# A change to a kernel

A Trainium2 kernel in Tile. Each change is traced through the code before it is run; then its result is given, and at the end why.

## The inputs

From the reference program:

~~~python
D_MODEL = 1024
BATCH = 1
SEQ = 2048
DEPTH = 1
DN_HEADS = 8
DN_HEAD_DIM = 128
DN_WIDTH = DN_HEADS * DN_HEAD_DIM
DN_CONV = 3
DN_CHUNK = 64
HY_WIDTH = 1024
HY_CONV = 3
HY_POS_DIM = 33
HY_FILTER_HIDDEN = 64
HY_MIN_DECAY = 3.07
HY_MAX_DECAY = 15.35
NORM_EPS = 1e-6
IN_SIZES = (3 * DN_WIDTH, DN_WIDTH, 2 * DN_HEADS, 2 * DN_HEADS,
            3 * HY_WIDTH, HY_WIDTH, 2 * D_MODEL)
IN_WIDTH = 4 * DN_WIDTH + 4 * DN_HEADS + 4 * HY_WIDTH + 2 * D_MODEL
kernel_name = "hybrid_gdn_hyena_parallel_encoder"
_drawn_inputs = setup_inputs
def setup_inputs(seed: int = 0) -> dict:
    key = jax.random.key(seed)
    ks = jax.random.split(key, 24)
    f32 = jnp.float32
    nrm = lambda k, shape, scale: jax.random.normal(k, shape, f32) * scale
    Dp = DEPTH
    x = jax.random.normal(ks[0], (BATCH, SEQ, D_MODEL), f32)
    norm_in_w = 1.0 + nrm(ks[1], (Dp, D_MODEL), 0.02)
    w_in = nrm(ks[2], (Dp, D_MODEL, IN_WIDTH), D_MODEL ** -0.5)
    dn_conv_w = nrm(ks[3], (Dp, DN_CONV, 3 * DN_WIDTH), DN_CONV ** -0.5)
    dn_a_log = jnp.log(jax.random.uniform(ks[4], (Dp, 2, DN_HEADS), f32, 1.0, 16.0))
    dt = jnp.exp(jax.random.uniform(ks[5], (Dp, 2, DN_HEADS), f32, math.log(1e-3), math.log(1e-1)))
    dn_dt_bias = dt + jnp.log(-jnp.expm1(-dt))
    dn_norm_w = 1.0 + nrm(ks[6], (Dp, DN_HEAD_DIM), 0.02)
    hy_conv_w = nrm(ks[7], (Dp, HY_CONV, 3 * HY_WIDTH), HY_CONV ** -0.5)
    hy_w1 = nrm(ks[8], (Dp, HY_POS_DIM, HY_FILTER_HIDDEN), HY_POS_DIM ** -0.5)
    hy_b1 = nrm(ks[9], (Dp, HY_FILTER_HIDDEN), 0.02)
    hy_w2 = nrm(ks[10], (Dp, HY_FILTER_HIDDEN, HY_FILTER_HIDDEN), HY_FILTER_HIDDEN ** -0.5)
    hy_b2 = nrm(ks[11], (Dp, HY_FILTER_HIDDEN), 0.02)
    hy_w3 = nrm(ks[12], (Dp, HY_FILTER_HIDDEN, 2 * HY_WIDTH), 0.1 * HY_FILTER_HIDDEN ** -0.5)
    hy_freq = 1.0 + nrm(ks[13], (Dp, HY_FILTER_HIDDEN), 0.02)
    base_decay = jnp.log(jnp.linspace(HY_MIN_DECAY, HY_MAX_DECAY, HY_WIDTH, dtype=f32))
    hy_log_decay = jnp.tile(base_decay, 2)[None, :] + nrm(ks[14], (Dp, 2 * HY_WIDTH), 0.05)
    hy_bias = nrm(ks[15], (Dp, HY_WIDTH), 0.1)
    w_dn_out = nrm(ks[16], (Dp, DN_WIDTH, D_MODEL), DN_WIDTH ** -0.5)
    w_hy_out = nrm(ks[17], (Dp, HY_WIDTH, D_MODEL), HY_WIDTH ** -0.5)
    w_out = nrm(ks[18], (Dp, D_MODEL, D_MODEL), D_MODEL ** -0.5)
    norm_out_w = 1.0 + nrm(ks[19], (D_MODEL,), 0.02)
    return {"x": x, "norm_in_w": norm_in_w, "w_in": w_in, "dn_conv_w": dn_conv_w,
            "dn_a_log": dn_a_log, "dn_dt_bias": dn_dt_bias, "dn_norm_w": dn_norm_w,
            "hy_conv_w": hy_conv_w, "hy_w1": hy_w1, "hy_b1": hy_b1, "hy_w2": hy_w2,
            "hy_b2": hy_b2, "hy_w3": hy_w3, "hy_freq": hy_freq, "hy_log_decay": hy_log_decay,
            "hy_bias": hy_bias, "w_dn_out": w_dn_out, "w_hy_out": w_hy_out, "w_out": w_out,
            "norm_out_w": norm_out_w}
def setup_inputs(seed=0):
    import zlib
    import numpy as np
    out = dict(_drawn_inputs(seed))
    spreads = {}
    factors = {'norm_in_w': 3.9,
     'dn_norm_w': 64.0,
     'hy_b1': 7.012,
     'hy_b2': 6.454,
     'hy_freq': 8.0,
     'norm_out_w': 8.045,
     'dn_a_log': 3.807,
     'dn_dt_bias': 2.7}
    for name, (base, spread) in spreads.items():
        noise = np.random.default_rng([zlib.crc32(name.encode()), seed]).standard_normal(out[name].shape)
        drawn = base * np.exp(spread * noise) if base else spread * noise
        out[name] = __import__('jax').numpy.asarray(drawn.astype(out[name].dtype))
    for name, factor in factors.items():
        out[name] = (out[name] * factor).astype(out[name].dtype)
    return out
~~~

## The kernel

This version passes the check below. Parts that the changes do not touch are left out, as marked.

~~~python
import math
from contextlib import ExitStack
from functools import partial
import numpy as np
import concourse.bacc as _bacc
import concourse.bass as bass
import concourse.tile as _tile
from concourse import mybir
from concourse.bass_utils import run_bass_kernel_spmd as _run
F32 = mybir.dt.float32
F32R = mybir.dt.float32r
AF = mybir.ActivationFunctionType
ALU = mybir.AluOpType
AX = mybir.AxisListType
PSUM = bass.MemoryType.PSUM
DRAM = bass.MemoryType.DRAM
L = 2048
D = 1024
H = 8
# ... lines 20 to 27 stand in the diff
    h = ((u + 0x7FF + ((u >> 12) & 1)) & np.uint32(0xFFFFF000)).view(np.float32)
    return [h, v - h]
def _fft_consts():
# ... lines 31 to 44 left out
    mi = np.zeros((32, 2, 64, 64, 2))
# ... lines 46 to 102 left out
    w3 = g(hy_w3)[0]
# ... lines 104 to 125 left out
def many(g, n):
    for i, _ in enumerate(g):
        if i % n == n - 1:
            yield
def pace(g, n, m):
    k = 0
    for i, _ in enumerate(g):
# ... lines 133 to 135 left out
class Ring:
    def __init__(self, pool, n, shape, dt, name):
        self.t = [pool.tile(shape, dt, name=f"{name}{i}") for i in range(n)]
        self.i = 0
    def next(self):
        t = self.t[self.i % len(self.t)]
        self.i += 1
        return t
class K:
    def __init__(self, nc, tc, A, out):
        self.nc, self.tc, self.A, self.out = nc, tc, A, out
        self.filler = iter(())
        self.later = []
    def load(self, out, in_):
        self.nc.sync.dma_start(out=out, in_=in_)
    def store(self, out, in_):
        self.nc.sync.dma_start(out=out, in_=in_)
    def split(self, h, l, src, eng_h=None, eng_l=None):
        nc = self.nc
        if eng_h == "act":
            nc.scalar.activation(h, src, AF.Copy)
        else:
            (eng_h or nc.vector).tensor_copy(h, src)
        (eng_l or nc.gpsimd).tensor_tensor(l, src, h.bitcast(F32), op=ALU.subtract)
    def mm3(self, ps, ah, al, bh, bl, first=True, last=True):
        nc = self.nc
        nc.tensor.matmul(ps, lhsT=ah, rhs=bh, start=first, stop=False)
        nc.tensor.matmul(ps, lhsT=ah, rhs=bl, start=False, stop=False)
        nc.tensor.matmul(ps, lhsT=al, rhs=bh, start=False, stop=last)
    def consts(self, pool, dram):
        nc, A = self.nc, self.A
        t = pool.tile([128, 6, 128], F32, name="masks")
        self.load(t, A["masks"])
        self.ms = [t[:, 0], t[:, 2]]
# ... lines 170 to 175 stand in the diff
        nc = self.nc
        P, N = y.shape
        k = pool.tile([P, N], F32, name="rk", tag=f"rk{P}")
# ... lines 179 to 188 left out
    def filt_hidden(self, pp, hd_dram):
        nc, tc, A = self.nc, self.tc, self.A
        N = 256
        with tc.tile_pool(name="fh", bufs=1, side="right") as cp:
# ... lines 193 to 206 left out
            for ck in range(L * 2 // N + 1):
# ... lines 208 to 216 left out
                if prev is not None:
                    p2 = pp.tile([128, N], F32, name="p2", tag="fb")
                    nc.tensor.matmul(p2, lhsT=w2, rhs=prev, start=True, stop=True)
                    y2 = cp.tile([128, N], F32, name="y2")
# ... lines 221 to 224 left out
                    for d in range(2):
                        ps_, cs = slice(64 * d, 64 * d + 64), slice(32 * d, 32 * d + 32)
# ... lines 227 to 232 left out
    def filt_taps(self, pp, hd_dram, rk_dram):
        nc, tc, A = self.nc, self.tc, self.A
        N = 256
        with tc.tile_pool(name="ft", bufs=1, side="right") as cp:
# ... lines 237 to 242 left out
            self.split(fkh, fkl, fk)
            prev = None
            for i in range(4 * 32 + 1):
                if i < 4 * 32:
# ... lines 247 to 253 stand in the diff
                        self.split(w3h, w3l, w3)
                        ld = cp.tile([128, N], F32, name="ld")
                        for r in range(4):
                            self.load(ld[32 * r:32 * r + 32], A["ld"][r % 2:r % 2 + 1, cs].broadcast_to([32, N]))
                        nc.scalar.activation(ld, ld, AF.Exp)
                    hd = cp.tile([128, 128], F32, name="hd", bufs=2)
                    self.load(hd, hd_dram[:, 128 * p:128 * p + 128])
                    hh = cp.tile([128, 128], F32R, name="hh", bufs=2)
                    hl = cp.tile([128, 128], F32R, name="hl", bufs=2)
# ... lines 263 to 274 stand in the diff
                    fl = cp.tile([128, N], F32R, name="fl", bufs=2)
                    self.split(fh, fl, f)
                if prev is not None:
# ... lines 278 to 284 stand in the diff
                    prev = (p, cs, fh, fl)
                yield
    def filt_freq(self, pp, rk_dram, kf_dram):
# ... lines 288 to 301 stand in the diff
                    h = cp.tile([128, N], F32R, name="h")
                    l = cp.tile([128, N], F32R, name="l")
# ... lines 304 to 310 stand in the diff
                    self.store(kf_dram[qs, :, qcs], ev)
                if i < 4 * 32:
                    prev = (s, cs, m, h, l)
                yield
    def conv_freq(self, pp, ru_dram, kf_dram, r2_dram):
        nc, tc, A = self.nc, self.tc, self.A
        sl = lambda t: t.rearrange("a (b s) c -> (a b) s c", s=32)
        ru, r2 = sl(ru_dram), sl(r2_dram)
        lo, hi = slice(0, 64), slice(64, 128)
        with tc.tile_pool(name="cf", bufs=2) as cp:
            prev = None
            for i in range(65):
                if i < 64:
                    s, c = i // 2, i % 2
                    cs = slice(512 * c, 512 * c + 512)
                    T = lambda n, dt=F32, b=1: cp.tile([128, 512], dt, name=n, bufs=b)
# ... lines 327 to 329 left out
                    raw = T("raw", b=2)
# ... lines 331 to 336 left out
                    else:
                        nc.gpsimd.memset(kk[:, 1], 0.0)
                        self.load(kk[lo, 0], kf_dram[s, lo, cs])
                        self.load(kk[64:65, 0], kf_dram[s, 64:65, cs])
                        self.load(kk[65:128, 0], kf_dram[s, 1:64, cs])
                        self.load(kk[1:64, 1], kf_dram[s, 65:128, cs])
                        self.load(kk[65:128, 1], kf_dram[s, 65:128, cs])
                    h, l = T("h", F32R, 3), T("l", F32R, 3)
# ... lines 345 to 351 stand in the diff
                    nc.gpsimd.tensor_tensor(y2, y2, kk[:, 1], op=ALU.mult)
                    nc.gpsimd.tensor_tensor(y, y, y2, op=ALU.add)
                    yh, yl = T("h", F32R, 3), T("l", F32R, 3)
                    self.split(yh, yl, y, eng_h="act", eng_l=nc.vector)
                if prev is not None:
# ... lines 357 to 363 stand in the diff
                    prev = (s, cs, m, yh, yl)
                yield
    def conv_back(self, pp, r2_dram, xz_dram, yg_dram):
        nc, tc, A = self.nc, self.tc, self.A
        with tc.tile_pool(name="cb", bufs=1) as cp:
            fi = cp.tile([128, 64], F32, name="fi")
            self.load(fi, A["fi"])
            for cb in range(8):
                xz = cp.tile([128, L], F32, name="xz")
                self.load(xz, xz_dram[cb])
# ... lines 374 to 380 stand in the diff
                        nc.tensor.matmul(ps[:, j], lhsT=r[:, j], rhs=fi, start=True, stop=True)
                    nc.vector.tensor_tensor(v(y), ps.rearrange("p a (u n) -> p (a u) n", n=32), v(xz), op=ALU.mult)
                    if g == 3:
                        self.store(yg_dram[cb], y)
                    yield
    def prep_h(self, xp, pp, nw, q):
        nc, A = self.nc, self.A
        ts_ = slice(256 * q, 256 * q + 256)
        S = [128, 4, 256]
# ... lines 390 to 399 left out
        ps = pp.tile([128, 256], F32, name="ss")
# ... lines 401 to 403 left out
        nc.scalar.activation(rb, ps, AF.Sqrt, scale=1.0 / D, bias=self.eps)
        nc.vector.reciprocal(rb, rb)
        for i in range(2):
            ks = slice(4 * i, 4 * i + 4)
# ... lines 408 to 411 left out
    def start(self, sz_dram):
        tc, A = self.tc, self.A
        with tc.tile_pool(name="x", bufs=1, side="right") as xp, tc.tile_pool(name="xw", bufs=4, side="right") as wp, \
                tc.tile_pool(name="xpp", bufs=2, space=PSUM) as pp, tc.tile_pool(name="xpj", bufs=3, space=PSUM) as pj:
# ... lines 416 to 418 left out
            for q in range(4):
# ... lines 420 to 423 left out
                if q < 2:
                    w.append(self.load_w(wp, A["wb"][24 + 2 * q + 1]))
                if q:
                    for h in range(4):
                        self.z_out(xp, h, q - 1, self.proj(pj, w[h], q - 1), sz_dram)
            for h in range(4):
# ... lines 430 to 447 stand in the diff
        ts_ = slice(512 * q, 512 * q + 512)
        for k in range(8):
            self.mm3(ps, w[0][:, k], w[1][:, k], self.hh[:, k, ts_], self.hl[:, k, ts_], k == 0, k == 7)
            if k in (2, 5, 7):
                next(self.filler, None)
# ... lines 453 to 459 left out
        nc.scalar.activation(out, ps, AF.Copy, scale=cw[:, 1:2])
# ... lines 461 to 472 left out
    def quarters(self, wp, pp, pool, src, cw, tag, done, w=None):
# ... lines 474 to 485 left out
    def hyena_in(self, wp, pp, tp, ru_dram, xz_dram):
        nc, tc, A = self.nc, self.tc, self.A
        cw = self.chy
        with tc.tile_pool(name="hy", bufs=1) as hp:
# ... lines 490 to 518 left out
                    pt = tp.tile([128, 4, 128], F32, name="pt")
# ... lines 520 to 524 left out
                    pt = tp.tile([128, 4, 128], F32, name="pt")
                    for j in range(4):
                        nc.tensor.matmul(pt[:, j], lhsT=fau[:, j % 2], rhs=ut[g // 2][:, 2 * (g % 2) + j // 2], start=True, stop=True)
                    ev = hp.tile([128, 4, 128], F32, name="ev", bufs=2)
# ... lines 529 to 557 left out
    def gates_in(self, pp, tp):
        nc, tc, A = self.nc, self.tc, self.A
        with tc.tile_pool(name="ba", bufs=2, side="right") as dp:
            raw = dp.tile([128, 8, 32], F32, name="baw", bufs=1)
# ... lines 562 to 567 left out
            for q in range(4):
                ps = pp.tile([64, 512], F32, name="pjb", tag="pj")
                for k in range(8):
                    for i, h in enumerate((self.hh, self.hl)):
# ... lines 572 to 574 left out
                bt = dp.tile([64, 512], F32, name="bt")
                nc.scalar.activation(bt, ps, AF.Copy)
# ... lines 577 to 588 stand in the diff
        with tc.tile_pool(name="di", bufs=2) as dp:
            def sums(h, j, sq, q):
                ps = tp.tile([128, 4], F32, name="pss", tag="pt")
                for c in range(4):
                    nc.tensor.matmul(ps[:, c:c + 1], lhsT=sq[:, 128 * c:128 * c + 128], rhs=self.ones[:, 0:1], start=True, stop=True)
# ... lines 594 to 596 left out
            def turn(h, r, q):
# ... lines 598 to 600 left out
                v = dp.tile([128, 4, 128], F32, name="sq")
                nc.vector.tensor_tensor(v, ps, self.kn[:, h, 4 * q:4 * q + 4].rearrange("p (a b) -> p a b", b=1).broadcast_to([128, 4, 128]), op=ALU.mult)
                put(h, 1, q, v)
                if q == 3:
                    ready(h)
# ... lines 606 to 615 stand in the diff
                put(h, (2, 0)[j], q, r.rearrange("p (c t) -> p c t", c=4))
                sq = dp.tile([128, 512], F32, name="sq")
                nc.gpsimd.tensor_tensor(sq, r, r, op=ALU.mult)
                self.later.append(partial(sums, h, j, sq, q))
            for h in range(H):
# ... lines 621 to 628 left out
    def gates_out(self, wp, pp, gt_dram):
        nc, tc, A = self.nc, self.tc, self.A
        with tc.tile_pool(name="go", bufs=2) as dp:
            for b in range(16):
                w = self.load_w(wp, A["wb"][64 + b])
                for q in range(4):
                    ps = self.proj(pp, w, q)
                    th = dp.tile([128, 512], F32, name="th")
                    nc.scalar.activation(th, ps, AF.Tanh, scale=0.5)
                    self.store(gt_dram[b, :, 512 * q:512 * q + 512], th)
    def gates_small(self, dp, pba):
        nc, A = self.nc, self.A
        V = nc.vector
        S = [128, NCH, 16]
# ... lines 643 to 647 left out
        nc.scalar.activation(e, e, AF.Exp, scale=-1.0)
# ... lines 649 to 652 left out
        V.tensor_tensor(self.beta, m, r, op=ALU.mult)
# ... lines 654 to 661 left out
        nc.scalar.activation(e, e, AF.Exp, scale=-1.0)
# ... lines 663 to 676 left out
        nc, A = self.nc, self.A
# ... lines 678 to 686 left out
    def delta_scalars(self, pool):
        S = [128, NCH, 16]
        self.mhalf = pool.tile([128, NCH], F32, name="mhalf")
# ... lines 690 to 696 stand in the diff
    def key_scalars(self, pool, h, j):
        nc = self.nc
        s = self.ss[:, j, h]
        nc.vector.tensor_scalar(s, s, EPS, None, op0=ALU.add)
# ... lines 701 to 703 left out
        rk = pool.tile([128, NCH], F32, name="rk")
        nc.vector.reciprocal(rk, s)
# ... lines 706 to 712 stand in the diff
        for g in range(4):
            cs = slice(4 * g, 4 * g + 4)
            col = lambda t, d: t[:, cs, 8 * d + h:8 * d + h + 1].broadcast_to(S4)
            kq, pk = [], []
            for n, i in (("ka", 0), ("qa", 2)):
                t = P.tile(S4, F32, name=n)
                self.load(t, kvq[h][cs, :, i].rearrange("c p t -> p c t"))
                kq.append(t)
            yield
            for r, n in enumerate("ab"):
                t = pp.tile(S4, F32, name="pk" + n, tag="f" + n)
                for j in range(4):
# ... lines 725 to 731 stand in the diff
                nc.tensor.matmul(pd, lhsT=self.ms[d], rhs=gm, start=True, stop=True)
                e = gm
                nc.scalar.activation(e, pd, AF.Exp)
                o = P.tile(S4, F32, name="co")
                nc.gpsimd.tensor_tensor(o, e, col(self.an, d), op=ALU.mult)
# ... lines 737 to 758 stand in the diff
            n = 31 - j
            t = P.tile([128, 240], F32, name="tm")
            tv = t[:, :n * j].rearrange("p (a b) -> p a b", b=j)
            nc.vector.tensor_tensor(tv, x[:, j + 1:, j:j + 1].broadcast_to([128, n, j]),
                                    x[:, j:j + 1, :j].broadcast_to([128, n, j]), op=ALU.mult)
            nc.vector.tensor_tensor(x[:, j + 1:, :j], x[:, j + 1:, :j], tv, op=ALU.add)
            if j % 3 == 0:
                yield
        nc.gpsimd.affine_select(x, x, pattern=[[1, 32], [-1, 32]], compare_op=ALU.is_gt, fill=0.0,
                                base=0, channel_multiplier=0)
# ... lines 769 to 847 stand in the diff
            for d in range(2):
                h, c = at(n, d)
                a = P.tile([128, 3, 128], F32, name=f"kvq{d}", bufs=3)
                self.load(a, kvq[h][c])
                b = P.tile([128, 2, 128], F32, name=f"ep{d}", bufs=3)
# ... lines 853 to 862 left out
        def finish(h, g, o, msq):
            cs = slice(4 * g, 4 * g + 4)
# ... lines 865 to 871 left out
            ps = pp.tile([128, 4, 128], F32, name="tr", tag="tr")
# ... lines 873 to 952 left out
        for _ in fin:
            pass
    def evac(self, o, i):
        self.ne = getattr(self, "ne", 0) + 1
        if self.ne % 2:
            self.nc.scalar.activation(o, i, AF.Copy)
        else:
# ... lines 960 to 970 stand in the diff
        N = ts_.stop - ts_.start
        r = []
        for cb in range(8):
            f = rp.tile([128, N], F32, name="rf", bufs=2)
            self.load(f, src[cb, :, ts_])
# ... lines 976 to 980 left out
    def dn_out(self, w, pp, og_dram, gt_dram, mh_dram):
        nc, tc = self.nc, self.tc
        with tc.tile_pool(name="ro", bufs=2) as rp:
            yield
            for q in range(4):
                ts_ = slice(512 * q, 512 * q + 512)
                r = self.rows(rp, og_dram, ts_, 10)
                for b in range(8):
                    gt = rp.tile([128, 512], F32, name="gt")
# ... lines 990 to 997 stand in the diff
            for _ in self.filler:
                pass
    def hy_out(self, wy, wo, pp, yg_dram, gt_dram, mh_dram):
        nc, tc, A = self.nc, self.tc, self.A
        N = 256
        with tc.tile_pool(name="rh", bufs=2) as rp:
            nw = rp.tile([128, D], F32, name="now", bufs=1)
            self.load(nw, A["nout"].broadcast_to([128, D]))
            def last(t, mh, ml):
                ts_ = slice(128 * t, 128 * t + 128)
                os_ = slice(128 * (t % 2), 128 * (t % 2) + 128)
                x = rp.tile([128, D], F32, name="x")
                self.load(x, A["x"][ts_])
                sq = rp.tile([128, 2], F32, name="sq")
                for c in range(2):
# ... lines 1013 to 1020 stand in the diff
                r = rp.tile([128, 1], F32, name="r")
                nc.vector.tensor_tensor(r, sq[:, 0:1], sq[:, 1:2], op=ALU.add)
                nc.scalar.activation(r, r, AF.Sqrt, scale=1.0 / D, bias=self.eps)
# ... lines 1024 to 1027 left out
            for e in range(L // N + 1):
                if e < L // N:
                    ts_ = slice(N * e, N * e + N)
                    r = self.rows(rp, yg_dram, ts_, 10)
                    mh = rp.tile([128, 8, N], F32R, name="mh")
                    ml = rp.tile([128, 8, N], F32R, name="ml")
                    for b in range(8):
                        gt = rp.tile([128, N], F32, name="gt")
# ... lines 1036 to 1044 stand in the diff
                if prev:
                    for t in range(2):
                        last(2 * (e - 1) + t, *prev)
                prev = (mh, ml)
    def run(self):
        nc, tc, A = self.nc, self.tc, self.A
        with tc.tile_pool(name="dr", bufs=1, space=DRAM) as dr, tc.tile_pool(name="c", bufs=1) as cp:
            T = lambda n, *s: dr.tile(list(s), F32, name=n)
            ru, rk, r2 = T("ru", 32, 128, D), T("rk", 32, 128, D), T("r2", 32, 128, D)
# ... lines 1054 to 1063 stand in the diff
            with ExitStack() as right:
                with tc.tile_pool(name="hT", bufs=1) as hp:
                    self.hh = hp.tile([128, 8, L], F32R, name="hh")
                    self.hl = hp.tile([128, 8, L], F32R, name="hl")
# ... lines 1068 to 1074 stand in the diff
                                    yield from self.filt_freq(fp, rk, kf)
                                self.filler = pace(filter1(), 3, 4)
                                self.hyena_in(wp, pp, tp, ru, xz)
                                for _ in self.filler:
                                    pass
                            self.delta_scalars(right.enter_context(tc.tile_pool(name="sc", bufs=1, side="right", **rt)))
# ... lines 1081 to 1087 stand in the diff
                        P = right.enter_context(tc.tile_pool(name="ch", bufs=1, side="right", **rt))
                        cps = right.enter_context(tc.tile_pool(name="chp", bufs=1, space=PSUM, **rt))
                        self.filler = many(self.chain(P, cps, kvq, ep, sz, og), 2)
                        self.gates_out(wp, pp, gt)
                        for _ in self.filler:
# ... lines 1093 to 1100 stand in the diff
                    g = self.dn_out(w, pp, og, gt[0:8], mh)
                    next(g)
                    self.filler = conv()
# ... lines 1104 to 1110 stand in the diff
def kernel(**inputs):
    arrays = {**_arrange(**inputs), **_consts()}
    nc = _bacc.Bacc("TRN2", target_bir_lowering=False, num_devices=1)
    A = {n: nc.dram_tensor(f"in_{n}", list(a.shape), mybir.dt.from_np(a.dtype), kind="ExternalInput").ap()
# ... lines 1115 to 1120 left out
~~~

## The check

Each version is built for the chip and then run in the instruction-level simulator with its race detector on. The run must end, and the outputs must be finite and agree with the reference within bounds. A version can fail by a data race, a semaphore race, a deadlock, NaN or inf, wrong values, a read of memory that it has not written, or a refusal by the build. The simulator fills memory that was never written with NaN and refuses most reads of bytes that still belong to an earlier tile. Tile gives a tile its slot at its first write; tiles of one tag take their slots in the order in which the code first writes them, while other ready work may be reordered; a deadlock over slots is found when the kernel is built.

## Change 1, to the kernel above

~~~diff
--- before.py
+++ after.py
@@ -20,8 +20,8 @@
 NCH = 16
 EPS = 1e-6
 TWO_PI = 2.0 * math.pi
-CBLK = [[(slice(0, 64), slice(32, 128)), (slice(64, 96), slice(96, 128))],
-        [(slice(64, 128), slice(0, 96)), (slice(32, 64), slice(0, 32))]]
+PAIRS = [((0, 1), (2, 3)), ((1, 0), (3, 2))]
+HALF = (slice(0, 64), slice(64, 128))
 def _split(v):
     v = np.asarray(v, np.float32)
     u = v.view(np.uint32)
@@ -170,6 +170,8 @@
         self.mi = [t[:, 1], t[:, 3]]
         self.ones = t[:, 4]
         self.ident = t[:, 5]
+        self.fold = pool.tile([128, 64], F32, name="fold")
+        nc.vector.tensor_tensor(self.fold, self.ident[:, :64], self.ident[:, 64:], op=ALU.add)
         self.eps = pool.tile([128, 1], F32, name="eps")
         nc.vector.memset(self.eps, EPS)
     def sin(self, pool, y):
@@ -247,7 +249,7 @@
                     c, p = i // 32, i % 32
                     cs = slice(N * c, N * c + N)
                     if p == 0:
-                        w3 = cp.tile([128, N], F32, name="w3", tag="f")
+                        w3 = cp.tile([128, N], F32, name="w3", tag="f", bufs=2)
                         self.load(w3, A["w3"][:, cs])
                         w3h = cp.tile([128, N], F32R, name="w3h")
                         w3l = cp.tile([128, N], F32R, name="w3l")
@@ -263,12 +265,12 @@
                     self.split(hh, hl, hd)
                     pf = pp.tile([128, N], F32, name="pf", tag="fa")
                     self.mm3(pf, hh, hl, w3h, w3l)
-                    wn = cp.tile([128, N], F32, name="wn")
+                    wn = cp.tile([128, N], F32, name="wn", bufs=2)
                     nc.scalar.activation(wn, ld, AF.Exp, scale=tn[:, p:p + 1])
-                    f = cp.tile([128, N], F32, name="f")
+                    f = cp.tile([128, N], F32, name="f", bufs=2)
                     nc.vector.tensor_tensor(f, pf, wn, op=ALU.mult)
                     if p == 0:
-                        hb = cp.tile([1, N], F32, name="hb", tag="wn")
+                        hb = cp.tile([1, N], F32, name="hb", tag="wn", bufs=2)
                         self.load(hb, A["hb"][:, cs])
                         nc.vector.tensor_tensor(f[0:1], f[0:1], hb, op=ALU.add)
                     fh = cp.tile([128, N], F32R, name="fh", bufs=2)
@@ -278,7 +280,7 @@
                     qp, qcs, qh, ql = prev
                     pk = pp.tile([128, N], F32, name="pk", tag="fb")
                     self.mm3(pk, fkh, fkl, qh, ql)
-                    ev = cp.tile([128, N], F32, name="ev")
+                    ev = cp.tile([128, N], F32, name="ev", bufs=2)
                     nc.scalar.activation(ev, pk, AF.Copy)
                     self.store(rk_dram[qp, :, qcs], ev)
                 if i < 4 * 32:
@@ -288,14 +290,14 @@
         nc, tc, A = self.nc, self.tc, self.A
         rk = rk_dram.rearrange("a (b s) c -> (a b) s c", s=32)
         N = 256
-        with tc.tile_pool(name="kf", bufs=2, side="right") as cp:
+        with tc.tile_pool(name="kf", bufs=4, side="right") as cp:
             prev = None
             for i in range(4 * 32 + 1):
                 if i < 4 * 32:
                     s, c = i // 4, i % 4
                     cs = slice(N * c, N * c + N)
                     if c == 0:
-                        m = cp.tile([128, 2, 128], F32R, name="m")
+                        m = cp.tile([128, 2, 128], F32R, name="m", bufs=2)
                         nc.gpsimd.dma_start(out=m, in_=A["mbi"][s, :, 0:2])
                     raw = cp.tile([128, N], F32, name="raw")
                     self.load(raw, rk[:, s, cs])
@@ -304,7 +306,7 @@
                     self.split(h, l, raw)
                 if prev is not None:
                     qs, qcs, qm, qh, ql = prev
-                    pk = pp.tile([128, N], F32, name="pk", tag="fb")
+                    pk = pp.tile([128, N], F32, name="pk", tag="fa" if i % 2 else "fb")
                     self.mm3(pk, qm[:, 0], qm[:, 1], qh, ql)
                     ev = cp.tile([128, N], F32, name="ev")
                     nc.scalar.activation(ev, pk, AF.Copy)
@@ -345,7 +347,7 @@
                     self.split(h, l, raw, eng_l=nc.vector)
                     px = pp.tile([128, 512], F32, name="px", tag="fa")
                     self.mm3(px, m[:, 0], m[:, 1], h, l)
-                    y, y2 = T("y"), T("y2")
+                    y, y2 = T("y", b=2), T("y2", b=2)
                     nc.scalar.activation(y2[lo], px[hi], AF.Copy, scale=-1.0)
                     nc.scalar.activation(y2[hi], px[lo], AF.Copy)
                     nc.vector.tensor_tensor(y, px, kk[:, 0], op=ALU.mult)
@@ -357,7 +359,7 @@
                     qs, qcs, qm, qh, ql = prev
                     pi = pp.tile([128, 512], F32, name="pi", tag="fb")
                     self.mm3(pi, qm[:, 2], qm[:, 3], qh, ql)
-                    ev = cp.tile([128, 512], F32, name="ev", bufs=1)
+                    ev = cp.tile([128, 512], F32, name="ev")
                     nc.scalar.activation(ev, pi, AF.Copy)
                     self.store(r2[:, qs, qcs], ev)
                 if i < 64:
@@ -374,7 +376,7 @@
                 y = cp.tile([128, L], F32, name="y")
                 v = lambda t: t.rearrange("p (n b) -> p b n", b=64)[:, 16 * g:16 * g + 16]
                 for g in range(4):
-                    r = cp.tile([128, 8, 128], F32, name="r", bufs=2)
+                    r = cp.tile([128, 8, 128], F32, name="r", bufs=4)
                     self.load(r, r2_dram[8 * g:8 * g + 8, :, 128 * cb:128 * cb + 128].rearrange("a p c -> p a c"))
                     ps = pp.tile([128, 8, 64], F32, name="py", tag="fa")
                     for j in range(8):
@@ -430,18 +432,19 @@
                 self.z_out(xp, h, 3, self.proj(pj, w[h], 3), sz_dram)
     def z_out(self, pool, h, q, ps, sz_dram):
         nc = self.nc
-        th = pool.tile([128, 512], F32, name="th", bufs=1)
-        nc.scalar.activation(th, ps, AF.Tanh, scale=0.5)
-        r = pool.tile([128, 512], F32, name="r", bufs=2)
-        nc.vector.scalar_tensor_tensor(r, th, 1.0, ps, op0=ALU.add, op1=ALU.mult)
+        r = pool.tile([128, 512], F32, name="th", bufs=2)
+        nc.scalar.activation(r, ps, AF.Tanh, scale=0.5)
+        nc.vector.scalar_tensor_tensor(r, r, 1.0, ps, op0=ALU.add, op1=ALU.mult)
         nc.vector.tensor_scalar(r, r, self.dnw, None, op0=ALU.mult)
         self.store(sz_dram[h, :, 512 * q:512 * q + 512], r)
     def load_w(self, wp, src):
-        raw = wp.tile([128, 8, 128], F32, name="wraw", bufs=1)
-        self.load(raw, src)
         wh = wp.tile([128, 8, 128], F32R, name="wh")
         wl = wp.tile([128, 8, 128], F32R, name="wl")
-        self.split(wh, wl, raw)
+        for i in range(2):
+            ks = slice(4 * i, 4 * i + 4)
+            raw = wp.tile([128, 4, 128], F32, name="wraw", bufs=1)
+            self.load(raw, src[:, ks])
+            self.split(wh[:, ks], wl[:, ks], raw)
         return wh, wl
     def proj(self, pp, w, q):
         ps = pp.tile([128, 512], F32, name="pj")
@@ -577,12 +580,6 @@
                 for j in range(4):
                     nc.tensor.matmul(pba[:, 4 * q + j], lhsT=bt[:, 128 * j:128 * j + 128], rhs=i2, start=True, stop=True)
             self.gates_small(dp, pba)
-            for d in range(2):
-                ds_ = slice(8 * d, 8 * d + 8)
-                for m, o in ((self.mi[d], self.eg), (self.ms[d], self.es), (self.ones, self.gt)):
-                    ps = tp.tile([128, NCH, 8], F32, name="cs", tag="pt")
-                    nc.tensor.matmul(ps, lhsT=m, rhs=self.g[:, :, ds_], start=True, stop=True)
-                    nc.scalar.activation(o[:, :, ds_], ps, AF.Exp)
     def delta_in(self, wp, pp, tp, kvq, sz_dram, ready):
         nc, tc, A = self.nc, self.tc, self.A
         cw = self.cdn
@@ -606,10 +603,9 @@
             def put(h, w, q, t):
                 self.store(kvq[h][4 * q:4 * q + 4, :, w].rearrange("c p t -> p c t"), t)
             def done(h, j, q, o):
-                th = dp.tile([128, 512], F32, name="th", bufs=1)
-                nc.scalar.activation(th, o, AF.Tanh)
-                r = dp.tile([128, 512], F32, name="r")
-                nc.vector.scalar_tensor_tensor(r, th, 1.0, o, op0=ALU.add, op1=ALU.mult)
+                r = dp.tile([128, 512], F32, name="th")
+                nc.scalar.activation(r, o, AF.Tanh)
+                nc.vector.scalar_tensor_tensor(r, r, 1.0, o, op0=ALU.add, op1=ALU.mult)
                 if j == 2:
                     self.later.append(partial(turn, h, r, q))
                     return
@@ -690,7 +686,7 @@
         self.nc.vector.memset(self.mhalf, -0.5)
         self.phalf = pool.tile([128, NCH], F32, name="phalf")
         self.nc.vector.memset(self.phalf, 0.5)
-        for n in ("beta", "g", "eg", "gt", "an", "es"):
+        for n in ("beta", "g", "an"):
             setattr(self, n, pool.tile(S, F32, name=n))
         self.ss = pool.tile([128, 2, H, NCH], F32, name="ss")
         self.kn = pool.tile([128, H, NCH], F32, name="kn")
@@ -706,7 +702,7 @@
         for d in range(2):
             an = self.an[:, :, 8 * d + h]
             nc.vector.scalar_tensor_tensor(an, self.beta[:, :, 8 * d + h], -1.0, rk, op0=ALU.mult, op1=ALU.mult)
-    def corr(self, P, pp, h, kvq, dg, cdr, ep):
+    def corr(self, P, pp, h, kvq, dg, c32, c64, ep):
         nc = self.nc
         S4 = [128, 4, 128]
         blk = lambda b: slice(32 * b, 32 * b + 32)
@@ -725,7 +721,7 @@
                     nc.tensor.matmul(t[:, j], lhsT=kq[0][:, j], rhs=kq[r][:, j], start=True, stop=True)
                 pk.append(t)
             for d in range(2):
-                gm = P.tile(S4, F32, name="gm")
+                gm = P.tile(S4, F32, name="gm", bufs=2)
                 nc.gpsimd.tensor_tensor(gm, self.mi[d].rearrange("p (a b) -> p a b", a=1).broadcast_to(S4), col(self.g, d), op=ALU.mult)
                 yield
                 pd = pp.tile(S4, F32, name="pd", tag="fc")
@@ -737,22 +733,25 @@
                 nc.vector.tensor_tensor(o, pk[0], o, op=ALU.mult)
                 od = P.tile([128, 4, 32], F32, name="od")
                 for b in range(4):
-                    nc.gpsimd.tensor_copy(od[blk(b)], o[blk(b), :, blk(b)])
+                    nc.scalar.activation(od[blk(b)], o[blk(b), :, blk(b)], AF.Copy)
                 self.store(dg[d, cs].rearrange("c b j i -> (b j) c i"), od)
-                for rs, ks in CBLK[d]:
-                    self.store(cdr[d, rs, cs, ks], o[rs, :, ks])
+                for u, v in PAIRS[d]:
+                    self.store(c32[blk(u), cs, blk(v)], o[blk(u), :, blk(v)])
+                self.store(c64[HALF[d], cs, HALF[1 - d]], o[HALF[d], :, HALF[1 - d]])
                 sg = 1 - 2 * d
                 nc.gpsimd.affine_select(e, e, pattern=[[0, 4], [sg, 128]], compare_op=ALU.is_ge, fill=0.0,
                                         base=0, channel_multiplier=-sg)
                 nc.vector.tensor_tensor(e, pk[1], e, op=ALU.mult)
                 self.store(ep[d, cs, :, 1].rearrange("c p i -> p c i"), e)
                 yield
-    def invert32(self, P, dg, iv):
+    def invert32(self, P, dg, nf, tf):
         nc = self.nc
         lt = P.tile([128, 32, 32], F32, name="lt")
         x = P.tile([128, 32, 32], F32, name="xi")
-        for d, t in ((0, lt), (1, x)):
-            self.load(t[64 * d:64 * d + 64], dg[d].rearrange("c b j i -> (c b) j i"))
+        lanes = lambda t, p: t.rearrange("c (a p) r s -> p (c a) (r s)", p=2)[p]
+        for v in range(4):
+            d, p = v // 2, v % 2
+            self.load((lt, x)[d][32 * v:32 * v + 32].rearrange("p a b -> p (a b)"), lanes(dg[d], p))
         nc.vector.tensor_copy(x[0:64], lt[0:64].rearrange("p a b -> p b a"))
         yield
         for j in range(1, 31):
@@ -769,79 +768,106 @@
         nc.gpsimd.memset(x.rearrange("p a b -> p (a b)")[:, 0:1024:33], 1.0)
         xt = P.tile([128, 32, 32], F32, name="xt", tag="lt")
         nc.vector.tensor_copy(xt, x.rearrange("p a b -> p b a"))
-        for w, t in ((0, x), (1, xt)):
-            self.store(iv[w].rearrange("d c b r s -> (d c b) (r s)"), t.rearrange("p a b -> p (a b)"))
+        for v in range(4):
+            d, p = v // 2, v % 2
+            f = lambda t: t[32 * v:32 * v + 32].rearrange("p a b -> p (a b)")
+            self.store(lanes(nf[p ^ d], p), f((xt, x)[d]))
+            if p == d:
+                self.store(lanes(tf, p), f((x, xt)[d]))
         yield
-    def invert(self, P, pp, E, D64, iv, cdr, ep):
+    def invert(self, P, pp, Z, nf, tf, c32, c64, ep):
         nc = self.nc
         blk = lambda b: slice(32 * b, 32 * b + 32)
-        lo, hi = slice(0, 64), slice(64, 128)
-        for n in range(8):
-            d, g = n % 2, n // 2
+        pairs = PAIRS[0] + PAIRS[1]
+        lo, hi = HALF
+        G, ptw, p2w, T = Z
+        for g in range(4):
             cs = slice(4 * g, 4 * g + 4)
-            Ed, Dd = E[d], D64.next()
-            s64, t64 = (lo, hi) if d == 0 else (hi, lo)
-            prs = ((0, 1), (2, 3)) if d == 0 else ((1, 0), (3, 2))
-            Cd = P.tile([128, 4, 128], F32, name="C", bufs=2)
-            for rs, ks in CBLK[d]:
-                self.load(Cd[rs, :, ks], cdr[d, rs, cs, ks])
-            Ec, Dc = [P.tile([128, 4, 32], F32, name=n_) for n_ in ("Ec", "Dc")]
-            for t, w in ((Ec, 1 - d), (Dc, d)):
-                self.load(t, iv[w, d, cs].rearrange("c b r s -> (b r) c s"))
-            yield
-            for b in range(4):
-                nc.gpsimd.tensor_copy(Ed[blk(b), :, blk(b)], Ec[blk(b)])
-            for b in ((0, 1), (2, 3))[d]:
-                nc.gpsimd.tensor_copy(Dd[blk(b), :, 32 * (b % 2):32 * (b % 2) + 32], Dc[blk(b)])
-            pt = P.tile([128, 4, 32], F32, name="pt")
-            for s, t in prs:
-                ps = pp.tile([128, 4, 32], F32, name="l32", tag="lv")
-                for c in range(4):
-                    nc.tensor.matmul(ps[blk(t), c], lhsT=Cd[blk(s), c, blk(t)], rhs=Dc[blk(s), c], start=True, stop=True)
-                self.evac(pt[blk(t)], ps[blk(t)])
-            yield
-            for i, (s, t) in enumerate(prs):
-                ps = pp.tile([128, 4, 32], F32, name="l32", tag="lv")
-                for c in range(4):
-                    nc.tensor.matmul(ps[blk(s), c], lhsT=pt[blk(t), c], rhs=Ec[blk(t), c], start=True, stop=True)
-                self.evac(Ed[blk(s), :, blk(t)], ps[blk(s)])
-                if i == d:
-                    ps = pp.tile([128, 4, 32], F32, name="l32", tag="lv")
-                    for c in range(4):
-                        nc.tensor.matmul(ps[blk(t), c], lhsT=Ec[blk(t), c], rhs=pt[blk(t), c], start=True, stop=True)
-                    self.evac(Dd[blk(t), :, 32 * d:32 * d + 32], ps[blk(t)])
-            yield
-            p2 = P.tile([128, 4, 64], F32, name="p2")
+            Ca, Cb = [P.tile([128, 4, 128], F32, name=n) for n in ("Ca", "Cb")]
+            Dm, Em, Sm = [P.tile([128, 4, 32], F32, name=n) for n in ("Dm", "Em", "Sm")]
+            self.load(Ca, c32[:, cs])
+            self.load(Cb, c64[:, cs])
+            for t, f in ((Dm, tf), (Em, nf[1]), (Sm, nf[0])):
+                self.load(t, f[cs].rearrange("c b r s -> (b r) c s"))
+            yield
+            ps = pp.tile([128, 4, 32], F32, name="l32", tag="lv")
+            for c in range(4):
+                nc.tensor.matmul(ps[:, c], lhsT=Ca[:, c], rhs=Dm[:, c], start=True, stop=True)
+            for s, t in pairs:
+                self.evac(ptw[blk(t), :, blk(s)], ps[blk(t)])
+            for b, m in enumerate((Sm, Em, Em, Sm)):
+                self.evac(G[blk(b), :, blk(b)], m[blk(b)])
+            for b, m in enumerate((Em, Sm, Sm, Em)):
+                self.evac(T[blk(b), :, blk(b % 2)], m[blk(b)])
+            yield
+            ps = pp.tile([128, 4, 32], F32, name="l32", tag="lv")
+            for c in range(4):
+                nc.tensor.matmul(ps[:, c], lhsT=ptw[:, c], rhs=Em[:, c], start=True, stop=True)
+            for b, t, v in ((0, G, 1), (3, G, 2), (1, T, 0), (2, T, 1)):
+                self.evac(t[blk(b), :, blk(v)], ps[blk(b)])
+            yield
             ps = pp.tile([128, 4, 64], F32, name="l64", tag="lv")
             for c in range(4):
-                nc.tensor.matmul(ps[t64, c], lhsT=Cd[s64, c, t64], rhs=Dd[s64, c], start=True, stop=True)
-            self.evac(p2[t64], ps[t64])
+                nc.tensor.matmul(ps[:, c], lhsT=G[:, c], rhs=self.fold, start=True, stop=True)
+            D64 = P.tile([128, 4, 64], F32, name="D64")
+            self.evac(D64, ps)
             yield
             ps = pp.tile([128, 4, 64], F32, name="l64", tag="lv")
             for c in range(4):
-                nc.tensor.matmul(ps[s64, c], lhsT=p2[t64, c], rhs=Ed[t64, c, t64], start=True, stop=True)
-            self.evac(Ed[s64, :, t64], ps[s64])
-            self.store(ep[d, cs, :, 0].rearrange("c p i -> p c i"), Ed)
-            yield
-    def delta_prep(self, pp, kvq, dg, cdr, ep, iv, ready):
+                nc.tensor.matmul(ps[:, c], lhsT=Cb[:, c], rhs=D64[:, c], start=True, stop=True)
+            self.evac(p2w[hi, :, lo], ps[hi])
+            self.evac(p2w[lo, :, hi], ps[lo])
+            yield
+            ps = pp.tile([128, 4, 64], F32, name="l64", tag="lv")
+            for c in range(4):
+                nc.tensor.matmul(ps[:, c], lhsT=p2w[:, c], rhs=T[:, c], start=True, stop=True)
+            X = P.tile([128, 4, 64], F32, name="X")
+            self.evac(X, ps)
+            for d in range(2):
+                a, b = HALF[d], HALF[1 - d]
+                o = ep[d, cs, :, 0].rearrange("c p i -> p c i")
+                self.store(o[a, :, a], G[a, :, a])
+                self.store(o[a, :, b], X[a])
+                self.store(o[b, :, b], T[b])
+            yield
+    def delta_prep(self, pp, kvq, dg, c32, c64, ep, nf, tf, ready):
+        nc = self.nc
         with self.tc.tile_pool(name="co", bufs=1, side="right") as P:
-            E = [P.tile([128, 4, 128], F32, name=f"E{d}") for d in range(2)]
-            D64 = Ring(P, 2, [128, 4, 64], F32, "D")
-            for t in E + D64.t:
-                self.nc.gpsimd.memset(t, 0.0)
+            Z = [P.tile([128, 4, 128], F32, name=n) for n in ("G", "ptw", "p2w")]
+            Z.append(P.tile([128, 4, 64], F32, name="T"))
+            for t in Z:
+                nc.gpsimd.memset(t, 0.0)
+            for t in c32 + c64:
+                for g in range(4):
+                    self.store(t[:, 4 * g:4 * g + 4], Z[0])
+            for h in range(H):
+                for d in range(2):
+                    b, a = HALF[1 - d], HALF[d]
+                    for g in range(4):
+                        self.store(ep[h][d, 4 * g:4 * g + 4, b, 0, a].rearrange("c p i -> p c i"), Z[0][b, :, a])
             none = iter(())
+            n = len(c32)
             for h in range(H + 2):
                 while h < H and h not in ready:
                     yield
-                gs = [self.corr(P, pp, h, kvq, dg[h % 2], cdr[h], ep[h]) if h < H else none,
-                      self.invert32(P, dg[(h - 1) % 2], iv[h - 1]) if 1 <= h <= H else none,
-                      self.invert(P, pp, E, D64, iv[h - 2], cdr[h - 2], ep[h - 2]) if h >= 2 else none]
+                i, j, k = h, h - 1, h - 2
+                gs = [self.corr(P, pp, i, kvq, dg[i % 2], c32[i % n], c64[i % n], ep[i]) if i < H else none,
+                      self.invert32(P, dg[j % 2], nf[j % 2], tf[j % 2]) if 0 <= j < H else none,
+                      self.invert(P, pp, Z, nf[k % 2], tf[k % 2], c32[k % n], c64[k % n], ep[k]) if k >= 0 else none]
                 while gs:
                     gs = [g for g in gs if next(g, 1) is None]
                     yield
     def chain(self, P, pp, kvq, ep, sz_dram, og_dram):
         nc = self.nc
         N = H * NCH
+        for n in ("eg", "gt", "es"):
+            setattr(self, n, P.tile([128, NCH, 16], F32, name=n))
+        for d in range(2):
+            ds_ = slice(8 * d, 8 * d + 8)
+            for m, o in ((self.mi[d], self.eg), (self.ms[d], self.es), (self.ones, self.gt)):
+                ps = pp.tile([128, NCH, 8], F32, name="cs", tag="tr")
+                nc.tensor.matmul(ps, lhsT=m, rhs=self.g[:, :, ds_], start=True, stop=True)
+                nc.scalar.activation(o[:, :, ds_], ps, AF.Exp)
         ops, kts = {}, {}
         at = lambda n, d: (n // NCH, n % NCH if d == 0 else NCH - 1 - n % NCH)
         def fetch(n):
@@ -960,11 +986,13 @@
             self.nc.vector.tensor_copy(o, i)
     def out_w(self, wp, src):
         nc = self.nc
-        raw = wp.tile([128, 8, 128], F32, name="oraw", bufs=1)
-        self.load(raw.rearrange("p a b -> p (a b)") if len(src.shape) == 2 else raw, src)
-        h = wp.tile([128, 8, 128], F32R, name="owh")
-        l = wp.tile([128, 8, 128], F32R, name="owl")
-        self.split(h, l, raw, eng_l=nc.vector)
+        h = wp.tile([128, D], F32R, name="owh")
+        l = wp.tile([128, D], F32R, name="owl")
+        for i in range(2):
+            ks = slice(512 * i, 512 * i + 512)
+            raw = wp.tile([128, 512], F32, name="oraw", bufs=1)
+            self.load(raw, src[:, ks])
+            self.split(h[:, ks], l[:, ks], raw, eng_l=nc.vector)
         return h, l
     def rows(self, rp, src, ts_, n):
         nc = self.nc
@@ -990,8 +1018,9 @@
                     self.load(gt, gt_dram[b, :, ts_])
                     ps = pp.tile([128, 512], F32, name="pj")
                     for k in range(8):
-                        self.mm3(ps, w[b][0][:, k], w[b][1][:, k], r[k][0], r[k][1], k == 0, k == 7)
-                        if k in (3, 7):
+                        ks = slice(128 * k, 128 * k + 128)
+                        self.mm3(ps, w[b][0][:, ks], w[b][1][:, ks], r[k][0], r[k][1], k == 0, k == 7)
+                        if k in (2, 5, 7):
                             next(self.filler, None)
                     nc.vector.scalar_tensor_tensor(gt, gt, 1.0, ps, op0=ALU.add, op1=ALU.mult)
                     self.store(mh_dram[b, :, ts_], gt)
@@ -1013,8 +1042,7 @@
                     cs = slice(512 * c, 512 * c + 512)
                     ps = pp.tile([128, 512], F32, name="pf")
                     for k in range(8):
-                        v = [i.rearrange("p a b -> p (a b)")[:, cs] for i in wo[k]]
-                        self.mm3(ps, mh[:, k, os_], ml[:, k, os_], v[0], v[1], k == 0, k == 7)
+                        self.mm3(ps, mh[:, k, os_], ml[:, k, os_], wo[k][0][:, cs], wo[k][1][:, cs], k == 0, k == 7)
                     nc.vector.scalar_tensor_tensor(x[:, cs], ps, 0.5, x[:, cs], op0=ALU.mult, op1=ALU.add)
                     jk = rp.tile([128, 512], F32, name="jk", bufs=1)
                     nc.scalar.activation(jk, x[:, cs], AF.Square, accum_out=sq[:, c:c + 1])
@@ -1036,9 +1064,10 @@
                         self.load(gt, gt_dram[b, :, ts_])
                         ex = rp.tile([128, N], F32, name="ex")
                         self.load(ex, mh_dram[b, :, ts_])
-                        ps = pp.tile([128, N], F32, name="pj")
+                        ps = pp.tile([128, 512], F32, name="pj")[:, :N]
                         for k in range(8):
-                            self.mm3(ps, wy[b][0][:, k], wy[b][1][:, k], r[k][0], r[k][1], k == 0, k == 7)
+                            ks = slice(128 * k, 128 * k + 128)
+                        self.mm3(ps, wy[b][0][:, ks], wy[b][1][:, ks], r[k][0], r[k][1], k == 0, k == 7)
                         nc.vector.scalar_tensor_tensor(gt, gt, 1.0, ps, op0=ALU.add, op1=ALU.mult)
                         nc.gpsimd.tensor_tensor(gt, gt, ex, op=ALU.add)
                         self.split(mh[:, b], ml[:, b], gt, eng_h="act", eng_l=nc.vector)
@@ -1054,10 +1083,10 @@
             xz, yg, og, sz = T("xz", 8, 128, L), T("yg", 8, 128, L), T("og", 8, 128, L), T("sz", 8, 128, L)
             mh, hd, gt, kf = T("mh", 8, 128, L), T("hd", 128, 4096), T("gt", 16, 128, L), T("kf", 32, 128, D)
             dg = [T(f"dg{i}", 2, NCH, 4, 32, 32) for i in range(2)]
+            nf, tf = [T(f"nf{i}", 2, NCH, 4, 32, 32) for i in range(2)], [T(f"tf{i}", NCH, 4, 32, 32) for i in range(2)]
+            c32, c64 = [[T(f"c{n}_{i}", 128, NCH, 128) for i in range(3)] for n in (32, 64)]
             kvq = [T(f"kvq{h}", NCH, 128, 3, 128) for h in range(H)]
             ep = [T(f"ep{h}", 2, NCH, 128, 2, 128) for h in range(H)]
-            ivd = [T(f"ivd{h}", 2, 2, NCH, 4, 32, 32) for h in range(H)]
-            cdr = [T(f"cdr{h}", 2, 128, NCH, 128) for h in range(H)]
             self.consts(cp, None)
             self.small_inputs(cp)
             rt = dict(reuse_waits="tile")
@@ -1068,7 +1097,7 @@
                     self.start(sz)
                     with tc.tile_pool(name="w", bufs=2, **rt) as wp, tc.tile_pool(name="pj", bufs=3, space=PSUM, **rt) as pp:
                         with tc.tile_pool(name="tp", bufs=1, space=PSUM, **rt) as tp:
-                            with tc.tile_pool(name="fp1", bufs=1, space=PSUM, **rt) as fp:
+                            with tc.tile_pool(name="fp1", bufs=2, space=PSUM, **rt) as fp:
                                 def filter1():
                                     yield from self.filt_hidden(fp, hd)
                                     yield from self.filt_taps(fp, hd, rk)
@@ -1081,7 +1110,7 @@
                             self.gates_in(pp, tp)
                             with tc.tile_pool(name="fp2", bufs=1, space=PSUM, **rt) as fp:
                                 ready = set()
-                                self.filler = many(self.delta_prep(fp, kvq, dg, cdr, ep, ivd, ready), 2)
+                                self.filler = many(self.delta_prep(fp, kvq, dg, c32, c64, ep, nf, tf, ready), 2)
                                 self.delta_in(wp, pp, tp, kvq, sz, ready.add)
                                 for _ in self.filler:
                                     pass
@@ -1093,8 +1122,8 @@
                             pass
                         right.close()
             with tc.tile_pool(name="ow", bufs=14, **rt) as wp:
-                w = [self.out_w(wp, A["wdn"][b]) for b in range(8)]
-                with tc.tile_pool(name="opj", bufs=3, space=PSUM, **rt) as pp, tc.tile_pool(name="ofp", bufs=2, space=PSUM, **rt) as fp:
+                w = [self.out_w(wp, A["wdn"][b].rearrange("p a b -> p (a b)")) for b in range(8)]
+                with tc.tile_pool(name="opj", bufs=3, space=PSUM) as pp, tc.tile_pool(name="ofp", bufs=2, space=PSUM) as fp:
                     def conv():
                         yield from self.conv_freq(fp, ru, kf, r2)
                         yield from self.conv_back(fp, r2, xz, yg)
@@ -1104,7 +1133,7 @@
                     for _ in g:
                         pass
             with tc.tile_pool(name="ow2", bufs=16, **rt) as wp:
-                wy = [self.out_w(wp, A["why"][b]) for b in range(8)]
+                wy = [self.out_w(wp, A["why"][b].rearrange("p a b -> p (a b)")) for b in range(8)]
                 wo = [self.out_w(wp, A["wo"][:, k]) for k in range(8)]
                 with tc.tile_pool(name="opj2", bufs=4, space=PSUM, **rt) as pp:
                     self.hy_out(wy, wo, pp, yg, gt[8:16], mh)
~~~

### Trace

1. The diff, in order.
- `CBLK` becomes `PAIRS` and `HALF`.
- `consts` adds `self.fold` [128,64], the sum of the two column halves of `ident`.
- `filt_taps`: tags `f`, `wn`, `ev` get two buffers. `filt_freq`: pool of 4, `m` pinned at 2, `pk` alternates PSUM tags `fa`/`fb`.
- `conv_freq`: `y`, `y2` get 2, `ev` takes the pool's 2. `conv_back`: `r` goes from 2 to 4.
- `z_out` and `done` run in place in tag `th`; `load_w` splits in two halves through one `wraw`.
- `gates_in` loses the `eg`/`es`/`gt` sums; `chain` gains them. `delta_scalars` drops those names.
- `corr` writes DRAM `c32`/`c64`; `invert32` writes `nf`/`tf`; `invert` treats both directions together; `delta_prep` zeroes the new buffers.
- `out_w` yields flat [128,1024] tiles; `dn_out` and `last` slice them; `hy_out` takes `ps` as a slice of [128,512] and moves its `mm3` call.
- `run`: new DRAM tiles, `fp1` with two buffers, `opj`/`ofp` without `reuse_waits`.

2. PSUM space. `fp1` now holds `fa` and `fb` twice, 4 banks; `pj` has 3 and `tp` 1, so 8 of 8. `fp2` keeps `fa`, `fb`, `fc`, `lv` at one each: 4+3+1 = 8. During `dn_out`, `opj` 3 plus `ofp` 4 gives 7. In `opj2` the tags `pj` and `pf` have 4 each, 8 banks. `l64` at [128,4,64] is 1 KiB, inside a bank. These fit.

3. `fold`. Both inputs are SBUF, start partition 0, written by the `masks` load. For `j` in 0..63, `fold[j,j]` = 1 and `fold[64+j,j]` = 1. It is read in `invert`, long after `consts`.

4. Moved exponent sums. Does anything use `eg` before `chain`? The printed parts of `corr` use `self.g` and `self.an`; `key_scalars` uses `beta`, `an`. `gates_small` has lines left out, so its use of those names is not judged. `chain` writes `eg`, `es`, `gt` before its visible `fetch`; `self.g` lives in pool `sc`, entered on `right` and closed only after the filler is drained. PSUM tag `tr` is the [128,4,128] tag, large enough for [128,16,8].

5. In-place tanh. `nc.scalar.activation(r, ps, AF.Tanh...)`, then the vector op reads `r` and `ps` and writes `r` at the same addresses, element for element. One PSUM tensor input is within the VectorE limit. In `done`, `o` is kept until that operation. `turn` reads `r` later from tag `th`, which now follows the pool's two buffers, as the old tag `r` did.

6. `load_w`. For `i`=0 and `i`=1, `raw` covers k 0..3 and 4..7, and the two splits fill all eight blocks of `wh` and `wl`. The second `raw` waits for the first split's readers; none of them needs the second load, so no cycle arises.

7. `corr` blocks. For d=0 the pairs are (0,1),(2,3), for d=1 (1,0),(3,2): each 32-row block of `c32` is written in one column block, the other three staying zero. `c64` gets rows 0..63, columns 64..127 from d=0 and the reverse from d=1. Zeroing through `Z[0]` precedes the first `corr` and covers all 16 chunks. `Z[0]` is also `G`, whose later writes wait for the stores that read it. With three buffers, head h and head h-2 differ mod 3. Head h+3 reuses h's buffer one outer trip after `invert` of h has been drained. Nonzero positions are identical per head.

8. Inverses. `lanes` puts parity p of the four blocks on 32 partitions: 16 chunks times 2, by 1024 elements. The four values of `v` fill 128 partitions. Stores go to `nf[p^d]` for both parities, so `nf[0]` gets (d0,p0),(d1,p1) and `nf[1]` gets the others, while the unpacked slices come from different planes: `nf[0][:, b]` needs all b. Is that coverage complete?

9. Resolution of step 8: the allocation is `T(f"nf{i}", 2, NCH, 4, 32, 32)`, so `nf[j%2]` has two planes and `nf[p^d]` picks one. In plane 0, `lanes` parity 0 writes b=0,2 from d=0 and parity 1 writes b=1,3 from d=1: all four. Plane 1 is filled likewise, and `tf` by the two cases `p == d`. `Dm`, `Em`, `Sm` are therefore complete.

10. `invert` matmuls contract over all 128 rows; zero blocks of `ptw` and `p2w` come from the memset and only fixed blocks are overwritten. `G` is filled on diagonal blocks b=0..3 plus (0,1),(3,2); `T` on its blocks plus b=1, column block 0, and b=2, column block 1. The product with `fold` then adds the two row halves of `G`, transposed. In `ep`, the three stores per d fill three quadrants and `delta_prep` the zero fourth. Every PSUM tile here has `start=True` per column group c, with no group reopened after another column's start, so no partial sum is lost.

11. Flat output weights. `out_w` covers columns 0..511 and 512..1023; `wdn` and `why` are flattened and `wo` is already 2-D. In `dn_out`, k=0 slices 0:128 and k=7 slices 896:1024, and `mm3` is inside the loop. `last` slices `cs` inside its k loop. Both accumulate k=0..7 with first and last flags.

12. `hy_out`. The printed lines are
`for k in range(8):`
`    ks = slice(128 * k, 128 * k + 128)`
and then, at the indentation of the `for`,
`self.mm3(ps, wy[b][0][:, ks], ..., k == 0, k == 7)`.
The loop body is only the slice assignment. After it k=7, `ks`=896:1024, so for each b a single `mm3` runs, with `first`=False and `last`=True, on `r[7]`.

13. Consequence for e=0, b=0. Products k=0..6 are never issued: 7 of the 8 contraction blocks, 896 of 1024 channels, are missing from the Hyena projection. The same holds for b=7 and for e=7, so it is true on every trip.

14. The flag too: no matmul on this tile has `start=True`. The Trainium skill's PSUM page states that a matmul without `first_mm` adds where the written bit is set and overwrites where it is clear. In the banks last used by `dn_out`'s `pj` tiles, a complete group covered all 512 columns, so there the bits are set and old sums are added. From b=4 on, the 4 `pj` slots also carry the sum from four tiles before.

15. Does this end as a refused read or as wrong numbers? The accumulation touches bytes of an earlier tile, inside the matmul's own output. As an operand, `ps` is first read by VectorE after the matmul wrote all 256 columns, so that read meets fresh bytes. The stale sums come from finished finite matmuls, so NaN is not expected. A simulator that counts the accumulate as a read would refuse it instead; the printed lines do not decide that.

16. Reach: `gt` is `(gate+1)*ps`, plus `ex`, split into `mh`/`ml`, multiplied by `wo`, added to `x` and normalised. The Hyena branch is a full-sized part of the output, so the error is far above rounding.

17. Weighing. The remaining changes close on printed lines. The dedented `mm3` is certain on every schedule: seven eighths of a contraction are missing and stale sums are added. The forecast is finite outputs that disagree with the reference; the chief alternative is a refusal of the accumulate onto an earlier tile's bytes.

Verdict before the run: it gives wrong values (chance of passing: 2 in 100).

### Result

The version read memory that it had not written, or went out of bounds.

~~~text
RuntimeError: Attempt to read data for psum tensor pj_34226 (id: 2100) accessed memory that's potentially conflicting with
  - pj_33851 (line 1019, 
~~~

## Trying a fix

Steps 12 and 14 found this fault, and the refusal is the alternative of step 15. `pj_34226` is likely the `hy_out` tile `ps`, whose lone `mm3` with `first` False adds onto old bytes; `pj_33851`, at line 1019, is the earlier `pj` tile, likely of `dn_out`, still owning them.

~~~diff
--- before.py
+++ after.py
@@ -1068,5 +1068,5 @@
                         for k in range(8):
                             ks = slice(128 * k, 128 * k + 128)
-                        self.mm3(ps, wy[b][0][:, ks], wy[b][1][:, ks], r[k][0], r[k][1], k == 0, k == 7)
+                            self.mm3(ps, wy[b][0][:, ks], wy[b][1][:, ks], r[k][0], r[k][1], k == 0, k == 7)
                         nc.vector.scalar_tensor_tensor(gt, gt, 1.0, ps, op0=ALU.add, op1=ALU.mult)
                         nc.gpsimd.tensor_tensor(gt, gt, ex, op=ALU.add)
~~~

With `mm3` back inside `for k in range(8)`, the product for k=0 starts the group and overwrites all 256 columns, and k=1 to 7 add the rest, so no byte of an earlier tile is read. The patch adds no tile and no space. What remains is a second fault hidden behind the refusal, in `hy_out` or in the final comparison of values; the other changed parts closed on the printed lines, so that risk is small. Chance of passing: 92 in 100.

The patched version passed the check.

The pass confirms that moving the one call into the loop removes the refusal and that no second fault hid behind it in this check; the patched version was not run on a chip. The patch cures the fault, adds no order and gives up nothing of the change: the flat weight slices stay. By the diff's line count, line 1019 is the `ps` tile of `dn_out`. The `mm3` loops printed in `dn_out` and `last` need no mending.

## Why change 1 failed

The deciding rule is the stated check's: most reads of bytes that still belong to an earlier tile are refused. By the PSUM page of the Trainium skill, a matmul without `first_mm` adds where the written bit is set, so it needs the old contents. Before the change the call stood inside the k loop, and `k == 0` gave each tile its start. A chip would be harmed too: seven of eight blocks missing, stale sums added.

The trace in hindsight. Steps 12 to 14 reached the right lines; the error is in step 15, and step 17 ranked by it. Step 15 said of a simulator that counts the accumulate as a read that "the printed lines do not decide that". The stated check, put beside step 14, did decide it: an add to old contents is a read of them, so the refusal was to be expected at the first `mm3` of e = 0, b = 0, before any output exists to compare.

Step 15 looked instead at the later VectorE read, which indeed meets freshly written columns. The counts in steps 13 and 14 hold: 7 of 8 blocks, 896 of 1024 channels, four `pj` slots. The patched version passed with that one call moved, which bears out step 17's view that the remaining changes close, as far as this check reaches.

To carry over. When an edit moves a matmul out of its accumulation loop, check that every product is still issued and that each new PSUM tile still begins from defined contents: a first matmul with `start=True`, or, on trn2, zeros written to the tile first. With neither, where the written bits are set, the first accumulate adds to whatever the bank holds; when those bytes belong to an earlier tile, this simulator refuses the read before any wrong value can be compared.
